# A change to a kernel

A Trainium2 kernel in Tile for eight cores. Each change is traced through the code before it is run; then its result is given, and at the end why.

## The inputs

From the reference program:

~~~python
D_MODEL = 2048
BATCH = 1
SEQ = 256
DEPTH = 1
DILATED_GROUPS = ((128, 1), (512, 4), (2048, 16))
N_ATTN_GROUPS = len(DILATED_GROUPS)
HEADS_PER_GROUP = 4
HEAD_DIM = 128
N_ATTN_HEADS = N_ATTN_GROUPS * HEADS_PER_GROUP
QKV_W = N_ATTN_HEADS * HEAD_DIM
ATTN_OUT = HEADS_PER_GROUP * HEAD_DIM
REL_BUCKETS = 32
REL_MAX_DIST = 2048
D_INNER = 2 * D_MODEL
SSM_HEAD_DIM = 64
SSM_HEADS = D_INNER // SSM_HEAD_DIM
SSM_GROUPS = 8
HEADS_PER_SSM_GROUP = SSM_HEADS // SSM_GROUPS
D_STATE = 128
CONV_K = 4
CHUNK = 128
CONV_DIM = D_INNER + 2 * SSM_GROUPS * D_STATE
D_FF = ((8 * D_MODEL // 3 + 255) // 256) * 256
SPLITS = (QKV_W, QKV_W, QKV_W, D_INNER, CONV_DIM, SSM_HEADS, D_MODEL, D_MODEL)
N_IN = sum(SPLITS)
EPS = 1e-6
kernel_name = "hybrid_dilated_attn_ssd_gated_block"
_drawn_inputs = setup_float32
def setup_float32(seed: int = 0) -> dict:
    key = jax.random.key(0)
    ks = jax.random.split(key, 24)
    f32 = jnp.float32
    def nrm(k, shape, s):
        return jax.random.normal(k, shape, f32) * s
    dt0 = jnp.exp(jax.random.uniform(ks[10], (DEPTH, SSM_HEADS), f32)
                  * (math.log(0.1) - math.log(0.001)) + math.log(0.001))
    return {
        "x": nrm(ks[0], (BATCH, SEQ, D_MODEL), 1.0),
        "c": nrm(ks[1], (BATCH, D_MODEL), 1.0),
        "rel_bias": nrm(ks[2], (REL_BUCKETS, N_ATTN_HEADS), 0.5),
        "norm1_w": 1.0 + nrm(ks[3], (DEPTH, D_MODEL), 0.05),
        "norm2_w": 1.0 + nrm(ks[4], (DEPTH, D_MODEL), 0.05),
        "w_mod": nrm(ks[5], (DEPTH, D_MODEL, 6 * D_MODEL), D_MODEL ** -0.5),
        "b_mod": nrm(ks[6], (DEPTH, 6 * D_MODEL), 0.01),
        "w_in": nrm(ks[7], (DEPTH, D_MODEL, N_IN), D_MODEL ** -0.5),
        "conv_w": nrm(ks[8], (DEPTH, CONV_K, CONV_DIM), CONV_K ** -0.5),
        "conv_b": nrm(ks[9], (DEPTH, CONV_DIM), 0.01),
        "dt_bias": dt0 + jnp.log(-jnp.expm1(-dt0)),
        "a_log": jnp.log(jax.random.uniform(ks[11], (DEPTH, SSM_HEADS), f32, 1.0, 16.0)),
        "d_skip": 1.0 + nrm(ks[12], (DEPTH, SSM_HEADS), 0.1),
        "ssm_norm_w": 1.0 + nrm(ks[13], (DEPTH, D_INNER), 0.05),
        "w_attn_proj": nrm(ks[14], (DEPTH, ATTN_OUT, D_MODEL), ATTN_OUT ** -0.5),
        "w_ssm_proj": nrm(ks[15], (DEPTH, D_INNER, D_MODEL), D_INNER ** -0.5),
        "w_out": nrm(ks[16], (DEPTH, D_MODEL, D_MODEL), D_MODEL ** -0.5),
        "w_ffn_in": nrm(ks[17], (DEPTH, D_MODEL, 2 * D_FF), D_MODEL ** -0.5),
        "w_ffn_out": nrm(ks[18], (DEPTH, D_FF, D_MODEL), D_FF ** -0.5),
        "final_norm_w": 1.0 + nrm(ks[19], (D_MODEL,), 0.05),
    }
def setup_float32(seed=0):
    import zlib
    import numpy as np
    out = dict(_drawn_inputs(seed))
    spreads = {}
    factors = {'b_mod': 3.679, 'conv_b': 8.0, 'd_skip': 4.319, 'ssm_norm_w': 3.217}
    for name, (base, spread) in spreads.items():
        noise = np.random.default_rng([zlib.crc32(name.encode()), seed]).standard_normal(out[name].shape)
        drawn = base * np.exp(spread * noise) if base else spread * noise
        out[name] = __import__('jax').numpy.asarray(drawn.astype(out[name].dtype))
    for name, factor in factors.items():
        out[name] = (out[name] * factor).astype(out[name].dtype)
    return out
def setup_inputs():
    return {k: jnp.asarray(v).astype(jnp.bfloat16) for k, v in setup_float32(0).items()}
~~~

## The kernel

This version passes the check below. Parts that the changes do not touch are left out, as marked.

~~~python
import math
import ml_dtypes
import numpy as np
import concourse.bass as bass
from concourse import mybir
F32 = mybir.dt.float32
BF = mybir.dt.bfloat16
ACT = mybir.ActivationFunctionType
ALU = mybir.AluOpType
AX = mybir.AxisListType
GROUPS = [list(range(8))]
P = 128
D = 2048
S = 256
NK = D // P
DFF = 5632
FL = DFF // 8
EPS = 1e-6
NEG = -1e30
OFF_K, OFF_V, OFF_Z, OFF_X = 1536, 3072, 4608, 8704
OFF_B, OFF_C, OFF_DT, OFF_GA, OFF_GS = 12800, 13824, 14848, 14912, 16960
def input_shard_spec():
# ... lines 23 to 51 left out
def kernel(tc, ins, outs):
    nc = tc.nc
    V, A, G, T = nc.vector, nc.scalar, nc.gpsimd, nc.tensor
# ... lines 55 to 61 left out
    LN_SET, SILU_SET = "natural_log_exp_and_others", "silu_and_others"
    order_by_hand = tc.manual_schedule(engines={mybir.EngineType.PE, mybir.EngineType.Activation, mybir.EngineType.DVE, mybir.EngineType.Pool})
    def kview(ap):
        return ap.rearrange("(k p) n -> p k n", p=P)
    def bc(ap, shape):
        return ap.to_broadcast(list(shape))
# ... lines 68 to 73 left out
    ):
        def wtile(shape, name):
            return wp.tile(shape, BF, name=name, tag="w")
        def acc(shape=(P, 512), dt=F32):
            return pacc.tile(list(shape), dt, name="acc", tag="acc")
        def misc(shape=(P, 512), dt=F32):
            return pmisc.tile(list(shape), dt, name="misc", tag="misc")
        def sb(shape, dt, name):
            return sp.tile(list(shape), dt, name=name)
        def rs_(shape, dt, name, tag, bufs):
            return sp.tile(list(shape), dt, name=name, tag=tag, bufs=bufs)
# ... lines 85 to 88 left out
        FIRST = {"xn", "junk", "junk2", "zb", "ebc", "tabf", "tabb", "bvec", "cn", "bm", "vb", "row", "cT", "ss", "r1", "ce", "n1", "rb"}
        SECOND = {"M", "CE", "yg", "sq", "rs", "zs", "xdt", "xdec", "st", "bn"}
        def eb(shape, dt, name):
            pool = pools["e0"] if name in FIRST else pools["e1"] if name in SECOND else ep
            return pool.tile(list(shape), dt, name=name)
        def er(shape, dt, name, bufs, tag=None):
            pool = pools["e0"] if name in FIRST else pools["e1"]
            return pool.tile(list(shape), dt, name=name, tag=tag or name, bufs=bufs)
        loads = []
        limit = [8000]
        def sync_dep(i, prev):
            tc.add_manual_dep(
                i.ins,
                prev.ins.name,
                mybir.DependencyInfo(mybir.DependencyClass.Sync, mybir.DependencyReason.DATA),
                reason="bounded load queue",
            )
        def ld(out_ap, in_ap):
            i = nc.sync.dma_start(out=out_ap, in_=in_ap)
            n = math.prod(in_ap.shape) * 2 / 334
            if in_ap.shape[-1] < 256:
                n *= min(9, 256 / in_ap.shape[-1])
            left = limit[0] - n
            for prev, m in reversed(loads):
                left -= m
                if left < 0:
                    sync_dep(i, prev)
                    break
            loads.append((i, n))
        def load(name, src, step=4, tile=None):
            n = src.shape[0] // P
            t = wtile([P, n, src.shape[1]], name) if tile is None else tile
            v = kview(src)
            for s in range(0, n, step):
                ld(t[:, s:s + step, :], v[:, s:s + step, :])
            return t
        def cols(w, base, mul, n):
            return w[:, bass.ds(pid * mul + base, n)]
        cn = eb([32, P], BF, "cn")
        A.dma_start(out=cn[0:16, :], in_=ins["c"][0, :].rearrange("(k p) -> k p", p=P))
        A.dma_start(out=cn[16:32, :], in_=ins["norm1_w"][0, :].rearrange("(k p) -> k p", p=P))
# ... lines 130 to 135 left out
        def ldx(hf):
            for b in range(2):
                ld(xn[:, hf, b * 1024:(b + 1) * 1024], ins["x"][0, hf * P:(hf + 1) * P, b * 1024:(b + 1) * 1024])
# ... lines 139 to 165 left out
        wa = sb([P, 4, 256], BF, "wa")
        ld(wa[:], kview(ins["w_attn_proj"][0]))
        wm[2] = load("wm2", cols(w_mod, 2 * D, 256, 256))
        ws = [load(f"ws{i}", ins["w_ssm_proj"][0, 2048 * i:2048 * (i + 1), :]) for i in range(2)]
# ... lines 170 to 174 left out
        KF = (3, 3, 3, 3, 2, 2)
        KR = ((0, 64), (64, P), (192, P), (320, P), (448, P), (576, P))
        wf = []
        wfo = []
        def load_ffn(i, after={}):
            t = wtile([P, KF[i], 2 * FL], f"wf{i}")
            for kk in range(KF[i]):
                k = len(wf)
                for c, src in enumerate((gsrc, usrc)):
                    ld(t[:, kk, c * FL:(c + 1) * FL], src[:, k, :])
                    if 2 * kk + c in after:
                        sync_dep(loads[-1][0], after[2 * kk + c])
                wf.append(t[:, kk, :])
        def load_ffn_out(i):
            t = wtile([P, 2, D], f"wfo{i}")
            for s in range(2):
                r, n = KR[2 * i + s]
                ld(t[0:n, s, :], ins["w_ffn_out"][0, r:r + n, :])
                wfo.append(t[0:n, s, :])
# ... lines 194 to 232 left out
        def transpose(out_ap, in_ap):
            n = in_ap.shape[0]
            T.transpose(out_ap, in_ap, ident[0:n, 0:n])
# ... lines 236 to 244 left out
        def gemv_part(i, k0, k1):
            for k in range(k0, k1):
                if k < 2:
                    V.tensor_scalar(gv[:, k % 2, :], wm[i][:, k, :], ca32[:, k:k + 1], None, op0=ALU.mult)
                else:
                    V.scalar_tensor_tensor(gv[:, k % 2, :], wm[i][:, k, :], ca32[:, k:k + 1], gv[:, k % 2, :], op0=ALU.mult, op1=ALU.add)
        def gemv_mm():
            ps = acc()
            for t in range(2):
                for e in range(2):
                    T.matmul(ps[:, t:t + 1], lhsT=gv[:, e, t * P:(t + 1) * P], rhs=onef[:, 0:1], start=(t == 0 and e == 0), stop=(t == 1 and e == 1))
            return ps
        def gemv_out(i, ps):
            V.tensor_tensor(modo[:, i, :], ps[:, 0:2], bmT[:, :, i], op=ALU.add)
        modo = sb([P, 6, 2], F32, "modo")
        def mod_gemv(i):
            ps = acc()
            for k in range(NK):
                for t in range(2):
                    T.matmul(ps[:, t:t + 1], lhsT=wm[i][:, k, t * P:(t + 1) * P], rhs=ca[:, k:k + 1], start=(k == 0 and t == 0), stop=(k == NK - 1 and t == 1))
            V.tensor_tensor(modo[:, i, :], ps[:, 0:2], bmT[:, :, i], op=ALU.add)
        ss = eb([P, 2, 4], F32, "ss")
        r1 = eb([P, 2], F32, "r1")
        H = D // 4
        pts = [misc((P, 4, S), BF) for _ in range(4)]
        def stats_sum(hf):
            for b in range(2):
                junk = er([P, H], BF, "junk", 2)
                lo = 2 * b * H
                A.activation(junk[:], xn[:, hf, lo:lo + H], ACT.Square, accum_out=ss[:, hf, 2 * b:2 * b + 1])
                junk2 = er([P, H], BF, "junk2", 2)
                V.scalar_tensor_tensor(junk2[:], xn[:, hf, lo + H:lo + 2 * H], 1.0, xn[:, hf, lo + H:lo + 2 * H], op0=ALU.mult, op1=ALU.mult, accum_out=ss[:, hf, 2 * b + 1:2 * b + 2])
            A.copy(xo_n[:, hf, :], xn[:, hf, bass.ds(pid * 256, 256)])
            V.tensor_reduce(out=ss[:, hf, 0:1], in_=ss[:, hf, :], axis=AX.X, op=ALU.add)
            A.activation(r1[:, hf:hf + 1], ss[:, hf, 0:1], ACT.Ln, scale=1.0 / D, bias=epsc[:, 0:1])
            A.activation(r1[:, hf:hf + 1], r1[:, hf:hf + 1], ACT.Exp, scale=-0.5)
        def stats_scale(hf):
            for b in range(4):
                bs = slice(b * H, (b + 1) * H)
                V.tensor_scalar(xn[:, hf, bs], xn[:, hf, bs], r1[:, hf:hf + 1], None, op0=ALU.mult)
        def turn(hf):
            for k in range(NK):
                transpose(pts[k // 4][:, k % 4, hf * P:(hf + 1) * P], xn[:, hf, k * P:(k + 1) * P])
        def gather(dst, src, pattern, kind="repeat", stream=None):
            with tc.collective(replica_groups=GROUPS, shared_outs=[dst], sems=1, stream=stream) as cc:
                (recv,) = cc.sems
                inc = cc.remote_dma_broadcast_einops(dst, src, remote_sem=recv, **{kind: pattern})
                cc.wait_inc(recv, inc, acquire=[dst])
        AG2 = "R p f -> S p R f"
        A2A = "R p S f -> S p R f"
        G.affine_select(out=sel[:], in_=sel[:], pattern=[[-1, 8], [0, P]], compare_op=ALU.not_equal, fill=1.0, base=0, channel_multiplier=1)
        G.affine_select(out=sel[:], in_=sel[:], pattern=[[-1, 8], [0, P]], compare_op=ALU.not_equal, fill=1.0, base=-32, channel_multiplier=1)
        ca = sb([P, 16], BF, "ca")
        ce = eb([P, 16], F32, "ce")
        A.activation(ce[:], cT[:], ACT.Exp, scale=-1.0)
        V.tensor_scalar(ce[:], ce[:], 1.0, None, op0=ALU.add)
        V.reciprocal(ce[:], ce[:])
        V.tensor_tensor(ca32[:], cT[:], ce[:], op=ALU.mult)
# ... lines 303 to 305 left out
        for g in range(3):
            ps = acc()
            T.matmul(ps[0:1, :], lhsT=tabf[:, g:g + 1], rhs=ebc[:, g, :], start=True, stop=True)
            bps.append(ps)
        stats_sum(0)
        for g in range(3):
            A.copy(bvec[:, g, :], bps[g][0:1, bass.ds(half * -128 + 128, 384)])
        stats_scale(0)
        turn(0)
        stats_sum(1)
        pt = acc((P, 1024), BF)
        for t in range(2):
            transpose(pt[:, 6 * t:6 * t + 6], bm[:, t * P:(t + 1) * P])
# ... lines 319 to 321 left out
        mod_gemv(0)
        inc0 = cc0.remote_dma_broadcast_einops(mod_all[:], modo[:, 0:2, :].rearrange("p i t -> p (i t)"), remote_sem=cc0.sems[0], repeat=AG2)
        cc0.wait_inc(cc0.sems[0], inc0, acquire=[mod_all[:]])
        c0.__exit__(None, None, None)
        q_src = rs_([P, 8, 2, S], BF, "q_src", "q8a", 1)
        q_all = rs_([P, 8, 2, S], BF, "q_all", "q8b", 1)
        at_all = sb([P, 8, P], BF, "at_all")
        y_all = rs_([P, 2, 8, 4, P], BF, "y_all", "xx", 1)
        c1 = tc.collective(replica_groups=GROUPS, shared_outs=[q_all[:], at_all[:], y_all[:, 0], y_all[:, 1]], sems=4)
        cc1 = c1.__enter__()
        G.dma_start(out=row2[:, 256:512], in_=ins["b_mod"][:, bass.ds(pid * 256 + 5 * D, 256)])
# ... lines 333 to 335 left out
        bscr = nc.dram_tensor("bias_scratch", [1, 1152], BF)
        G.dma_start(out=bscr[:, :], in_=bvec[:].rearrange("p g i -> p (g i)"))
        L = eb([P, 8, 2, P], BF, "L")
# ... lines 339 to 341 left out
        def bias_read():
            for g in range(3):
                G.dma_start(out=braw[:, g, :], in_=bass.AP(bscr, g * 384, [[1, P], [1, S]]))
        turn(1)
        vT = sb([P, 6, 8], F32, "vT")
        vps = acc((P, 1024), BF)
        for i in range(6):
            transpose(vps[:, 8 * i:8 * i + 8], vb[:, i * P:(i + 1) * P])
        rb = eb([P, 24], F32, "rb")
        rpt = acc()
        T.matmul(rpt[:, 0:24], lhsT=oneb[0:1, :], rhs=row[:], start=True, stop=True)
        rps = rpt[:, 0:24]
        sc1 = eb([P, 8, 2], F32, "sc1")
        V.scalar_tensor_tensor(sc1[:], mod_all[:, :, 2:4], 1.0, n1[:].rearrange("p (r t) -> p r t", t=2), op0=ALU.add, op1=ALU.mult)
        hT = sb([P, NK, S], BF, "hT")
        for k in range(NK):
            s_ap = sc1[:, k // 2, k % 2:k % 2 + 1]
            b_ap = mod_all[:, k // 2, k % 2:k % 2 + 1]
            if (k // 4) % 2:
                A.activation(hT[:, k, :], pts[k // 4][:, k % 4, :], ACT.Identity, scale=s_ap, bias=b_ap)
            else:
                V.tensor_scalar(hT[:, k, :], pts[k // 4][:, k % 4, :], s_ap, b_ap, op0=ALU.mult, op1=ALU.add)
        KO = [k for a, b in zip(range(0, 4), range(4, 8)) for k in (a, b)]
        KO += [8 + k for k in KO]
        def proj(ps_ap, lhs, rhs=None, nk=NK):
            for k in range(nk):
                T.matmul(ps_ap, lhsT=lhs(k), rhs=(hT[:, k, :] if rhs is None else rhs(k)), start=(k == 0), stop=(k == nk - 1))
        dps, xps = acc(), [acc(), acc()]
        V.tensor_copy(vT[:].rearrange("p a b -> p (a b)"), vps[:, 0:48])
        V.tensor_copy(rb[:], rps[:, 0:24])
        for n, k in enumerate(KO):
            for i in range(2):
                T.matmul(xps[i][:, 0:S], lhsT=wx[0][:, k, i * P:(i + 1) * P], rhs=hT[:, k, :], start=(n == 0), stop=(n == NK - 1))
        for k in range(NK):
            for c in range(2):
                T.matmul(dps[:, 8 * c:8 * c + 8], lhsT=hT[:, k, c * P:(c + 1) * P], rhs=wdt[:, k, :], start=(k == 0 and c == 0), stop=(k == NK - 1 and c == 1))
        dsk = eb([P, 4], F32, "dsk")
        ea = eb([P, 8], F32, "ea")
# ... lines 380 to 385 left out
        def conv_tap(i, ps):
            A.activation(cacc[:, i, :], ps[:, 0:S], ACT.Identity, scale=vT[:, i, 3:4], bias=vT[:, i, 4:5])
        def conv_taps(i, ps):
            for j in (2, 1, 0):
                n = 3 - j
                V.scalar_tensor_tensor(cacc[:, i, n:], ps[:, 0:S - n], vT[:, i, j:j + 1], cacc[:, i, n:], op0=ALU.mult, op1=ALU.add)
        def conv_silu(i):
            A.activation(xbc[:, i, :], cacc[:, i, :], ACT.Silu)
# ... lines 394 to 399 left out
        dtx = eb([P, 2, 8], F32, "dtx")
        V.tensor_tensor(dtx[:], dps[:, 0:16].rearrange("p (c h) -> p c h", c=2), bc(rb[:, 0:8].unsqueeze(1), [P, 2, 8]), op=ALU.add)
        dtn = eb([P, 2, 8], F32, "dtn")
        V.scalar_tensor_tensor(dtn[:], dtx[:], -1.0, dtx[:], op0=ALU.mult, op1=ALU.min)
# ... lines 404 to 410 left out
        def x_block(i):
            ps = acc()
            if i < 4:
                proj(ps[:, 0:S], lambda k: wx[i // 2][:, k, (i % 2) * P:(i % 2) * P + P])
            else:
                proj(ps[:, 0:S], lambda k: wbc[:, k, i - 4, :])
            return ps
        conv_silu(0)
        conv_taps(1, xps[1])
        V.scalar_tensor_tensor(dt[:], dtx[:], 0.0, dtn[:], op0=ALU.max, op1=ALU.add)
        dA = eb([P, 2, 8], F32, "dA")
        V.scalar_tensor_tensor(dA[:], dt[:], -1.0, bc(ea[:].unsqueeze(1), [P, 2, 8]), op0=ALU.mult, op1=ALU.mult)
# ... lines 423 to 430 left out
        conv_silu(2)
        ps = misc()
        T.matmul(ps[:, 0:16], lhsT=tri[:], rhs=dA[:].rearrange("p c h -> p (c h)"), start=True, stop=True)
        T.matmul(ps[:, 16:24], lhsT=onef[:], rhs=dA[:, 0, :], start=True, stop=True)
        ac = eb([P, 3, 8], F32, "ac")
        V.tensor_copy(ac[:].rearrange("p c h -> p (c h)"), ps[:, 0:24])
        ps = misc()
        for c in range(2):
            T.matmul(ps[0:8, c * P:(c + 1) * P], lhsT=dA[:, c, :], rhs=tri[:], start=True, stop=True)
        V.tensor_copy(stk[0:8, :], ps[0:8, 0:S])
        V.tensor_tensor(stk[32:40, :], ps[0:8, 0:S], stk[0:8, :], op=ALU.subtract)
        dts = eb([P, 8], F32, "dts")
        V.tensor_tensor(dts[:], ac[:, 2, :], ac[:, 0, :], op=ALU.subtract)
        conv_taps(3, p3)
        V.tensor_tensor(L[64:128, :, :, :], bc(stk[0:64, :].rearrange("p (c s) -> p c s", c=2).unsqueeze(1), [64, 8, 2, P]), bc(nsel[:].unsqueeze(2), [64, 8, 2, P]), op=ALU.mult)
# ... lines 446 to 448 left out
        conv_taps(4, p4)
        bps = misc()
        for g in range(2):
            T.matmul(bps[:, g * S:(g + 1) * S], lhsT=anti[:], rhs=braw[:, g, :], start=True, stop=True)
        A.copy(bias[:, 0:2, :].rearrange("p g s -> p (g s)"), bps[:])
        bps = misc()
        T.matmul(bps[:, 0:S], lhsT=anti[:], rhs=braw[:, 2, :], start=True, stop=True)
        A.copy(bias[:, 2, :], bps[:, 0:S])
        p5 = x_block(5)
        conv_tap(5, p5)
# ... lines 459 to 461 left out
        def z_block(i, at_k=None, f=None):
            ps = acc()
            for k in range(NK):
                T.matmul(ps[:, 0:S], lhsT=wz[i // 2][:, k, (i % 2) * P:(i % 2) * P + P], rhs=hT[:, k, :], start=(k == 0), stop=(k == NK - 1))
                if k == at_k:
                    f()
            return ps
        M = eb([P, 8, 2, P], BF, "M")
        CE = eb([P, 8, P], BF, "CE")
        cbm = eb([P, 2, P], BF, "cbm")
        def edecay(q):
            ps = misc()
            for j in range(4):
                T.matmul(ps[:, j * P:(j + 1) * P], lhsT=L[0:64, 4 * q + j, 0, :], rhs=stk[0:64, P:S], start=True, stop=True)
            ex = er([P, 4, P], BF, "ex", 2)
            A.activation(ex[:].rearrange("p h l -> p (h l)"), ps[:], ACT.Exp)
            V.tensor_tensor(CE[:, 4 * q:4 * q + 4, :], ex[:], bc(xbc[:, 5, P:S].unsqueeze(1), [P, 4, P]), op=ALU.mult)
        def decay(hp):
            ps = misc()
            for hh in range(2):
                for c in range(2):
                    o = (2 * hh + c) * P
                    T.matmul(ps[:, o:o + P], lhsT=L[:, 2 * hp + hh, c, :], rhs=stk[:, c * P:(c + 1) * P], start=True, stop=True)
            neg = er([P, 512], F32, "neg", 1)
            A.activation(neg[:], ps[:], ACT.Relu, scale=-1.0)
            hs = slice(2 * hp, 2 * hp + 2)
            em = er([P, 2, S], BF, "em", 2)
            A.activation(em[:].rearrange("p h l -> p (h l)"), neg[:], ACT.Exp, scale=-1.0)
            V.tensor_tensor(M[:, hs, :, :].rearrange("p h c l -> p h (c l)"), em[:], bc(cbm[:].rearrange("p c l -> p (c l)").unsqueeze(1), [P, 2, S]), op=ALU.mult)
        def q_block(j):
            ps = acc()
            for k in range(NK):
                T.matmul(ps[:, 0:S], lhsT=wq[j // 2][:, k, (j % 2) * P:(j % 2) * P + P], rhs=hT[:, k, :], start=(k == 0), stop=(k == NK - 1))
            for k in range(2):
                T.matmul(ps[:, S:2 * S], lhsT=w9[:, k, j * P:(j + 1) * P], rhs=hq[:, k, :], start=(k == 0), stop=(k == 1))
            return ps
        def q_out(j, ps):
            V.tensor_copy(q_src[:, 2 * j, :, :].rearrange("p a s -> p (a s)"), ps[:])
            V.tensor_copy(q_src[:, 2 * j + 1, :, :], q_src[:, 2 * j, :, :])
# ... lines 501 to 506 left out
        q1 = q_block(1)
        ps = misc()
        for c in range(2):
            T.matmul(ps[:, c * P:(c + 1) * P], lhsT=xbc[:, 4, c * P:(c + 1) * P], rhs=xbc[:, 5, c * P:(c + 1) * P], start=True, stop=True)
# ... lines 511 to 517 left out
        for c in range(2):
            pt = misc((P, 1024), BF)
            for i in range(4):
                transpose(pt[:, i * P:(i + 1) * P], xbc[:, i, c * P:(c + 1) * P])
# ... lines 522 to 531 left out
        q_out(3, q3)
        f4 = lambda t: t.rearrange("p r a s -> p r (a s)")
        iq_ = cc1.remote_dma_broadcast_einops(f4(q_all[:]), f4(q_src[:]), remote_sem=cc1.sems[0], rearrange=A2A)
        cc1.wait_inc(cc1.sems[0], iq_, acquire=[q_all[:]])
        decay(2)
# ... lines 537 to 541 left out
        st = eb([P, 512], BF, "st")
        ps = misc()
        T.matmul(ps[:], lhsT=bn[:], rhs=xdec[:], start=True, stop=True)
        V.tensor_copy(st[:], ps[:])
        yg = eb([P, 4, S], F32, "yg")
        sq = eb([P, 4, S], BF, "sq")
        def z_act(i, ps):
            A.activation(zs[:, i, :], ps[:, 0:S], ACT.Silu)
        def y_mm(i):
            ps = misc()
            for hh in range(2):
                h = 2 * i + hh
                o = ps[64 * hh:64 * hh + 64, :]
                hc = slice(h * 64, h * 64 + 64)
                T.matmul(o[:, 0:P], lhsT=xdt[:, 0, hc], rhs=M[:, h, 0, :], start=True, stop=False)
                T.matmul(o[:, P:S], lhsT=xdt[:, 1, hc], rhs=M[:, h, 1, :], start=False, stop=False)
                T.matmul(o[:, P:S], lhsT=st[:, hc], rhs=CE[:, h, :], start=False, stop=True)
            V.scalar_tensor_tensor(yg[:, i, :], xbc[:, i, :], dsk[:, i:i + 1], ps[:, 0:S], op0=ALU.mult, op1=ALU.add)
        def y_out(i):
            V.tensor_tensor(yg[:, i, :], yg[:, i, :], zs[:, i, :], op=ALU.mult)
            A.activation(sq[:, i, :], yg[:, i, :], ACT.Square)
        z_act(0, zp0)
        zp1 = z_block(1)
# ... lines 565 to 576 left out
        def logits():
            for g in range(3):
                lps = misc()
                T.matmul(lps[:, 0:S], lhsT=qT[:, g, :], rhs=q_all[:, 3 + g, 0, :], start=True, stop=True)
                V.scalar_tensor_tensor(lg[:, g, :], lps[:, 0:S], 1.0 / math.sqrt(P), bias[:, g, :], op0=ALU.mult, op1=ALU.add)
        zp3 = z_block(3, 8, logits)
        y_mm(3)
# ... lines 584 to 587 left out
        mx = sb([P, 1], F32, "mx")
        V.tensor_reduce(out=mx[:], in_=lgf, axis=AX.X, op=ALU.max)
        V.tensor_scalar(mx[:], mx[:], -1.0, None, op0=ALU.mult)
        vn = sb([P, 6, P], BF, "vn")
        pt = misc((P, 1024), BF)
        for b in range(4):
            transpose(pt[:, b * P:(b + 1) * P], q_all[:, 6 + b // 2, 0, (b % 2) * P:(b % 2) * P + P])
        vps2 = misc()
        for b in range(2):
            for r in range(8):
                T.matmul(vps2[:, b * P:(b + 1) * P], lhsT=q_all[:, r, 1, b * P:(b + 1) * P], rhs=ident[:], start=(r == 0), stop=(r == 7))
        gt = sb([P, 2, 2, S], F32, "gt")
        def gate_mm(w, t, at_k=None, f=None):
            ps = acc()
            for k in range(NK):
                T.matmul(ps[:, 0:S], lhsT=w[:, k, t * P:(t + 1) * P], rhs=hT[:, k, :], start=(k == 0), stop=(k == NK - 1))
                if k == at_k:
                    f()
            return ps
        at = sb([P, P], BF, "at")
        def attn_out():
            ops = misc()
            for b in range(6):
                T.matmul(ops[:, 0:P], lhsT=vn[:, b, :], rhs=pT[:, b, :], start=(b == 0), stop=(b == 5))
            V.tensor_copy(at[:], ops[:, 0:P])
            iy_.append(cc1.remote_dma_broadcast_einops(at_all[:], at[:], remote_sem=cc1.sems[1], repeat=AG2))
        def gate_act(gi, t, ps):
            A.activation(gt[:, gi, t, :], ps[:, 0:S], ACT.Tanh, scale=0.5)
        sps = misc()
        def group_sum():
            for i in range(4):
                T.matmul(sps[:, 0:S], lhsT=oneb[:], rhs=sq[:, i, :], start=(i == 0), stop=(i == 3))
        g10 = gate_mm(wgs, 0, 1, group_sum)
        rs = eb([P, S], F32, "rs")
        A.activation(rs[:], sps[:, 0:S], ACT.Ln, scale=1.0 / 512, bias=epsc[:, 0:1])
        A.activation(rs[:], rs[:], ACT.Exp, scale=-0.5)
        yT = sb([P, 2, 4, P], BF, "yT")
        iy_ = []
        for h in range(2):
            hs = slice(h * P, (h + 1) * P)
            for i in range(4):
                V.scalar_tensor_tensor(yT[:, h, i, :], yg[:, i, hs], vT[:, i, 5:6], rs[:, hs], op0=ALU.mult, op1=ALU.mult)
            iy_.append(cc1.remote_dma_broadcast_einops(y_all[:, h].rearrange("p r i f -> p r (i f)"), yT[:, h].rearrange("p i f -> p (i f)"), remote_sem=cc1.sems[2 + h], repeat=AG2))
        sm = sb([P, 1], F32, "sm")
        pn = sb([P, 6, P], BF, "pn")
        pnf = pn[:].rearrange("p b d -> p (b d)")
        A.activation(pnf, lgf, ACT.Exp, bias=mx[:], accum_out=sm[:])
        A.preload_act_table_set(SILU_SET)
        V.reciprocal(sm[:], sm[:])
# ... lines 637 to 641 left out
        pT = sb([P, 6, P], BF, "pT")
        pt = misc((P, 1024), BF)
        for b in range(6):
            transpose(pt[:, b * P:(b + 1) * P], pn[:, b, :])
        V.tensor_copy(pT[:].rearrange("p b d -> p (b d)"), pt[:, 0:768])
        gate_act(1, 1, g11)
        g00 = gate_mm(wga, 0, 7, attn_out)
        for h in range(2):
            cc1.wait_inc(cc1.sems[2 + h], iy_[h], acquire=[y_all[:, h]])
        cc1.wait_inc(cc1.sems[1], iy_[2], acquire=[at_all[:]])
        c1.__exit__(None, None, None)
        gate_act(0, 0, g00)
        g01 = gate_mm(wga, 1)
        gate_act(0, 1, g01)
        A.preload_act_table_set(LN_SET)
        second.__exit__(None, None, None)
        early.__exit__(None, None, None)
        late = tc.sbuf_pool(name="late", bufs=1, reuse_waits="tile")
        lp = late.__enter__()
        def lb(shape, dt, name):
            return lp.tile(list(shape), dt, name=name)
        def lr(shape, dt, name, bufs, tag=None):
            return lp.tile(list(shape), dt, name=name, tag=tag or name, bufs=bufs)
        def fold(dst):
            ps = acc()
            for r in range(8):
                T.matmul(ps[:, 0:S], lhsT=ident[:], rhs=dst[:, r, :], start=(r == 0), stop=(r == 7))
            return ps
        ma = [lr([P, 8, S], BF, f"ma{h}", 2, tag="g4") for h in range(2)]
        sh_all = lb([P, 8, 2], F32, "sh_all")
        uh_ = rs_([P, 2, 8, S], BF, "uh", "q8b", 1)
        uh = [uh_[:, h, :, :] for h in range(2)]
        q2a = [lb([8, P], F32, f"q2a{h}") for h in range(2)]
        c2 = tc.collective(replica_groups=GROUPS, shared_outs=[ma[0][:], ma[1][:], sh_all[:], uh[0], uh[1], q2a[0][:], q2a[1][:]], sems=7)
        cc2 = c2.__enter__()
        def send2(i, dst, src, pattern=AG2):
            inc = cc2.remote_dma_broadcast_einops(dst, src, remote_sem=cc2.sems[i], repeat=pattern)
            return lambda: cc2.wait_inc(cc2.sems[i], inc, acquire=[dst])
        ag = lb([P, 2, S], F32, "ag")
        gemv_part(2, 0, 16)
        g1h = lb([P, 2], F32, "g1h")
        xo = lb([P, 2, S], F32, "xo")
        pt = misc((P, 1024), BF)
        for t in range(2):
            for hf in range(2):
                transpose(pt[:, t * S + hf * P:t * S + hf * P + P], xo_n[:, hf, t * P:(t + 1) * P])
        A.copy(xo[:].rearrange("p t s -> p (t s)"), pt[:, 0:512])
        mg = lb([P, 2, 2, P], BF, "mg")
        mt = lb([P, 2, 2, P], F32, "mt")
        waits = []
        for h in range(2):
            hs = slice(h * P, (h + 1) * P)
            for t in range(2):
                ps = acc()
                for n, (i, r) in enumerate([(i, r) for r in range(8) for i in range(4)]):
                    k = 4 * r + i
                    T.matmul(ps[:, 0:P], lhsT=ws[k // 16][:, k % 16, t * P:(t + 1) * P], rhs=y_all[:, h, r, i, :], start=(n == 0), stop=(n == 31))
                if h == 0 and t == 0:
                    for tt in range(2):
                        aps = acc()
                        for j in range(4):
                            T.matmul(aps[:, 0:S], lhsT=wa[:, j, tt * P:(tt + 1) * P], rhs=at_all[:, 2 * j:2 * j + 2, :].rearrange("p a b -> p (a b)"), start=(j == 0), stop=(j == 3))
                        V.scalar_tensor_tensor(ag[:, tt, :], gt[:, 0, tt, :], 1.0, aps[:, 0:S], op0=ALU.add, op1=ALU.mult)
                if h == 1 and t == 0:
                    gemv_out(2, gemv_mm())
                    V.tensor_scalar(g1h[:], modo[:, 2, :], 0.5, None, op0=ALU.mult)
                V.scalar_tensor_tensor(mt[:, h, t, :], gt[:, 1, t, hs], 1.0, ps[:, 0:P], op0=ALU.add, op1=ALU.mult)
                V.tensor_tensor(mg[:, h, t, :], mt[:, h, t, :], ag[:, t, hs], op=ALU.add)
            waits.append(send2(h, ma[h][:], mg[:, h].rearrange("p t f -> p (t f)")))
            if h == 0:
                mod_gemv(3)
                waits.append(send2(2, sh_all[:], modo[:, 3, :]))
        for w in waits:
            w()
        rowb = lb([P, 512], F32, "rowb")
        def rowb_part():
            ps = misc()
            T.matmul(ps[:], lhsT=oneb[0:1, :], rhs=row2[:], start=True, stop=False)
            for e in range(2):
                T.matmul(ps[:, 256:512], lhsT=onef[:], rhs=gv[:, e, :], start=False, stop=(e == 1))
            V.tensor_copy(rowb[:], ps[:])
        x2 = lb([P, 2, S], F32, "x2")
        up = lb([P, 2, 2, P], BF, "up")
        sq2 = lb([P, 2, S], BF, "sq2")
        q2r = lb([1, 2, P], F32, "q2r")
        s2 = lb([P, 2], F32, "s2")
        waits = []
        x2n = lb([P, 2, 256], F32, "x2n")
        def x2n_part(h):
            ps = misc()
            for t in range(2):
                T.matmul(ps[:, t * P:(t + 1) * P], lhsT=x2[:, t, h * P:(h + 1) * P], rhs=identf[:], start=True, stop=True)
            return lambda: V.tensor_copy(x2n[:, h, :], ps[:, 0:256])
        r2 = lb([P, S], F32, "r2")
        def r2_half(h):
            hs = slice(h * P, (h + 1) * P)
            ps = misc()
            T.matmul(ps[:, 0:P], lhsT=onef[0:8, :], rhs=q2a[h][:], start=True, stop=True)
            A.activation(r2[:, hs], ps[:, 0:P], ACT.Ln, scale=1.0 / D, bias=epsc[:, 0:1])
            A.activation(r2[:, hs], r2[:, hs], ACT.Exp, scale=-0.5)
        mod_gemv(4)
        s2_op = V.scalar_tensor_tensor(s2[:], modo[:, 4, :], 1.0, vT[:, 0:2, 6], op0=ALU.add, op1=ALU.mult)
        def w_out(h, t, at_n=None, f=None):
            hs = slice(h * P, (h + 1) * P)
            ps = acc()
            for n, (kt, r) in enumerate([(kt, r) for kt in range(2) for r in range(8)]):
                T.matmul(ps[:, 0:P], lhsT=wo[:, 2 * r + kt, t * P:(t + 1) * P], rhs=ma[h][:, r, kt * P:(kt + 1) * P], start=(n == 0), stop=(n == 15))
                if n == at_n:
                    f()
            V.scalar_tensor_tensor(x2[:, t, hs], ps[:, 0:P], g1h[:, t:t + 1], xo[:, t, hs], op0=ALU.mult, op1=ALU.add)
            i = V.tensor_scalar(up[:, h, t, :], x2[:, t, hs], s2[:, t:t + 1], None, op0=ALU.mult)
            A.activation(sq2[:, t, hs], x2[:, t, hs], ACT.Square)
            return i
        def send_u(h):
            waits.append(send2(3 + h, uh[h], up[:, h].rearrange("p t f -> p (t f)")))
        def q2_part(h):
            hs = slice(h * P, (h + 1) * P)
            ps = misc()
            for t in range(2):
                T.matmul(ps[:, 0:P], lhsT=oneb[:], rhs=sq2[:, t, hs], start=(t == 0), stop=(t == 1))
            V.tensor_copy(q2r[:, h, :], ps[0:1, 0:P])
            waits.append(send2(5 + h, q2a[h][:], q2r[:, h, :], "R p f -> S (R p) f"))
            send_u(h)
        w_out(0, 0)
        late_op = w_out(0, 1)
        for i in range(1, 6):
            load_ffn(i, {0: s2_op, 3: late_op} if i == 1 else {})
        limit[0] = 5000
        for i in range(3):
            load_ffn_out(i)
        wm[5] = load("wm5", cols(w_mod, 5 * D, 256, 256))
        w_out(1, 0, 11, lambda: q2_part(0))
        w_out(1, 1)
        waits[0]()
        waits[1]()
        r2_half(0)
        x2n_out = [x2n_part(0)]
        q2_part(1)
        x2n_out.append(x2n_part(1))
        for w in waits[2:]:
            w()
        c2.__exit__(None, None, None)
        h2 = lb([P, NK, S], BF, "h2")
        KA = 5
        def h2_part(k, h0, h1):
            tmp = lr([P, 2, P], F32, "h2t", 3)
            for h in range(h0, h1):
                V.tensor_tensor(tmp[:, h, :], uh[h][:, k // 2, (k % 2) * P:(k % 2) * P + P], r2[:, h * P:(h + 1) * P], op=ALU.mult)
            A.activation(h2[:, k, h0 * P:h1 * P], tmp[:, h0:h1, :].rearrange("p h f -> p (h f)"), ACT.Identity, bias=sh_all[:, k // 2, k % 2:k % 2 + 1])
        order = ["G0", "G1", "G4", "MX", "U0", "U1", "G2", "G3", "U2", "U3", "U4"]
        cpos = {"MX": 640}
        for i in range(5):
            cpos[f"G{i}"] = i * P
            cpos[f"U{i}"] = 768 + i * P
        banks = [acc(), misc(), acc(), misc(), acc(), misc()]
        where = {b: (banks[n // 2], (n % 2) * S) for n, b in enumerate(order)}
        KS = 13
        def ffn_mm(b, k, h0=0, h1=2):
            bank, o = where[b]
            n = order.index(b)
            T.matmul(bank[:, o + h0 * P:o + h1 * P], lhsT=wf[k][:, cpos[b]:cpos[b] + P], rhs=h2[:, k, h0 * P:h1 * P], start=(k == 0 and h0 == 0 and n % 2 == 0), stop=(k == NK - 1 and (n % 2 == 1 or n == 10)))
        for h in range(2):
            for k in range(KA):
                if h == 0 and k == KA - 2:
                    r2_half(1)
                if h == 0 and k == 0:
                    x2n_out[0]()
                if h == 0 and k == 1:
                    x2n_out[1]()
                if h == 1 or k == 0:
                    for kk in (range(KA) if h == 0 else (k,)):
                        h2_part(kk, h, h + 1)
                for b in order:
                    ffn_mm(b, k, h, h + 1)
        A.preload_act_table_set(SILU_SET)
        for k in range(KA, NK):
            h2_part(k, 0, 2)
            if k < KS:
                for b in order:
                    ffn_mm(b, k)
        for n in range(0, 11, 2):
            for k in range(KS, NK):
                for b in order[n:n + 2]:
                    ffn_mm(b, k)
        aT = lb([P, 6, S], BF, "aT")
        def ps_of(b, lo, n):
            bank, o = where[b]
            return bank[lo:lo + n, o:o + S]
        sg = lb([P, 6, S], F32, "sg")
        def silu(i, lo, b, blo):
            A.activation(sg[lo:lo + 64, i, :], ps_of(b, blo, 64), ACT.Silu)
        silu(0, 64, "G0", 0)
        silu(1, 0, "G0", 64)
        silu(1, 64, "G1", 0)
        silu(2, 0, "G1", 64)
        silu(4, 64, "G4", 0)
        silu(5, 0, "G4", 64)
        silu(5, 64, "MX", 0)
        silu(2, 64, "G2", 0)
        silu(3, 0, "G2", 64)
        silu(3, 64, "G3", 0)
        silu(4, 0, "G3", 64)
        V.tensor_tensor(aT[0:64, 0, :], sg[64:128, 0, :], ps_of("MX", 64, 64), op=ALU.mult)
        for i in range(1, 6):
            V.tensor_tensor(aT[:, i, :], sg[:, i, :], ps_of(f"U{i - 1}", 0, P), op=ALU.mult)
        A.preload_act_table_set(LN_SET)
        xx = rs_([P, 4, 8, 256], BF, "fx", "xx", 1)
        xs = [xx[:, h] for h in range(2)]
        xd = [xx[:, 2 + h] for h in range(2)]
        def ffn_out(h, q):
            ps = (acc, misc)[q % 2]()
            for k in range(6):
                n = KR[k][1]
                T.matmul(ps[:], lhsT=aT[0:n, k, h * P:(h + 1) * P], rhs=wfo[k][:, q * 512:(q + 1) * 512], start=(k == 0), stop=(k == 5))
            (A.copy if q % 2 else V.tensor_copy)(xs[h][:, 2 * q:2 * q + 2, :].rearrange("p s f -> p (s f)"), ps[:])
        pay = [lb([P, 258], BF, f"pay{h}") for h in range(2)]
        fa = [lr([P, 8, 258], BF, f"fa{h}", 2, tag="g4") for h in range(2)]
        res_ = rs_([P, 2, 8, 256], BF, "res", "q8a", 1)
        def final_fold(h):
            f = fold(xd[h])
            x3 = lr([P, 256], F32, "x3", 2)
            V.tensor_tensor(x3[:], f[:, 0:256], rowb[:, 256:512], op=ALU.mult)
            V.tensor_tensor(x3[:], x3[:], x2n[:, h, :], op=ALU.add)
            j3 = lr([P, 256], BF, "j3", 2)
            s3p = lr([P, 1], F32, "s3p", 2)
            A.activation(j3[:], x3[:], ACT.Square, accum_out=s3p[:])
            V.tensor_tensor(pay[h][:, 0:256], x3[:], rowb[:, 0:256], op=ALU.mult)
            V.tensor_copy(pay[h][:, 256:257], s3p[:])
            V.tensor_tensor(pay[h][:, 257:258], s3p[:], pay[h][:, 256:257], op=ALU.subtract)
        def final_store(h):
            s3 = lr([P, 1], F32, "s3", 2)
            V.tensor_reduce(out=s3[:], in_=fa[h][:, :, 256:258], axis=AX.XY, op=ALU.add)
            r3 = lr([P, 1], F32, "r3", 2)
            A.activation(r3[:], s3[:], ACT.Ln, scale=1.0 / D, bias=epsc[:, 0:1])
            A.activation(r3[:], r3[:], ACT.Exp, scale=-0.5)
            res = res_[:, h, :, :]
            for a, b, c in ((0, 3, 4), (4, 7, 8)):
                V.tensor_scalar(res[:, a:b, :], fa[h][:, a:b, 0:256], r3[:], None, op0=ALU.mult)
                A.activation(res[:, b:c, :], fa[h][:, b:c, 0:256], ACT.Copy, scale=r3[:])
                nc.sync.dma_start(out=out[0, h * P:(h + 1) * P, a * 256:c * 256], in_=res[:, a:c, :].rearrange("p r c -> p (r c)"))
        with tc.collective(replica_groups=GROUPS, shared_outs=[xd[0], xd[1], fa[0][:], fa[1][:]], sems=4) as cc:
            sems = list(cc.sems)
            def send(i, dst, src, **kind):
                inc = cc.remote_dma_broadcast_einops(dst, src, remote_sem=sems[i], **kind)
                cc.wait_inc(sems[i], inc, acquire=[dst])
            ffn_out(0, 0)
            gemv_part(5, 0, 6)
            ffn_out(0, 1)
            ffn_out(0, 2)
            gemv_part(5, 6, 11)
            ffn_out(0, 3)
            send(0, xd[0], xs[0], rearrange=A2A)
            ffn_out(1, 0)
            gemv_part(5, 11, 16)
            ffn_out(1, 1)
            ffn_out(1, 2)
            rowb_part()
            ffn_out(1, 3)
            send(1, xd[1], xs[1], rearrange=A2A)
            final_fold(0)
            send(2, fa[0][:], pay[0][:], repeat=AG2)
            final_fold(1)
            send(3, fa[1][:], pay[1][:], repeat=AG2)
            final_store(0)
            final_store(1)
        late.__exit__(None, None, None)
~~~

## The check

Each version is built for the chip and then run in the instruction-level simulator with its race detector on. The run must end, and the outputs must be finite and agree with the reference within bounds. A version can fail by a data race, a semaphore race, a deadlock, NaN or inf, wrong values, a read of memory that it has not written, or a refusal by the build. The simulator fills memory that was never written with NaN and refuses most reads of bytes that still belong to an earlier tile. Tile gives a tile its slot at its first write; tiles of one tag take their slots in the order in which the code first writes them, while other ready work may be reordered; a deadlock over slots is found when the kernel is built.

## Change 1, to the kernel above

~~~diff
--- before.py
+++ after.py
@@ -689,24 +689,32 @@
         mg = lb([P, 2, 2, P], BF, "mg")
         mt = lb([P, 2, 2, P], F32, "mt")
         waits = []
+        def w_ssm(h, t):
+            ps = acc()
+            for n, (i, r) in enumerate([(i, r) for r in range(8) for i in range(4)]):
+                k = 4 * r + i
+                T.matmul(ps[:, 0:P], lhsT=ws[k // 16][:, k % 16, t * P:(t + 1) * P], rhs=y_all[:, h, r, i, :], start=(n == 0), stop=(n == 31))
+            return ps
+        def merge(h, t, ps):
+            hs = slice(h * P, (h + 1) * P)
+            V.scalar_tensor_tensor(mt[:, h, t, :], gt[:, 1, t, hs], 1.0, ps[:, 0:P], op0=ALU.add, op1=ALU.mult)
+            V.tensor_tensor(mg[:, h, t, :], mt[:, h, t, :], ag[:, t, hs], op=ALU.add)
         for h in range(2):
-            hs = slice(h * P, (h + 1) * P)
-            for t in range(2):
-                ps = acc()
-                for n, (i, r) in enumerate([(i, r) for r in range(8) for i in range(4)]):
-                    k = 4 * r + i
-                    T.matmul(ps[:, 0:P], lhsT=ws[k // 16][:, k % 16, t * P:(t + 1) * P], rhs=y_all[:, h, r, i, :], start=(n == 0), stop=(n == 31))
-                if h == 0 and t == 0:
-                    for tt in range(2):
-                        aps = acc()
-                        for j in range(4):
-                            T.matmul(aps[:, 0:S], lhsT=wa[:, j, tt * P:(tt + 1) * P], rhs=at_all[:, 2 * j:2 * j + 2, :].rearrange("p a b -> p (a b)"), start=(j == 0), stop=(j == 3))
-                        V.scalar_tensor_tensor(ag[:, tt, :], gt[:, 0, tt, :], 1.0, aps[:, 0:S], op0=ALU.add, op1=ALU.mult)
-                if h == 1 and t == 0:
-                    gemv_out(2, gemv_mm())
-                    V.tensor_scalar(g1h[:], modo[:, 2, :], 0.5, None, op0=ALU.mult)
-                V.scalar_tensor_tensor(mt[:, h, t, :], gt[:, 1, t, hs], 1.0, ps[:, 0:P], op0=ALU.add, op1=ALU.mult)
-                V.tensor_tensor(mg[:, h, t, :], mt[:, h, t, :], ag[:, t, hs], op=ALU.add)
+            if h == 0:
+                sps2 = [w_ssm(0, t) for t in range(2)]
+                for t in range(2):
+                    aps = acc()
+                    for j in range(4):
+                        T.matmul(aps[:, 0:S], lhsT=wa[:, j, t * P:(t + 1) * P], rhs=at_all[:, 2 * j:2 * j + 2, :].rearrange("p a b -> p (a b)"), start=(j == 0), stop=(j == 3))
+                    V.scalar_tensor_tensor(ag[:, t, :], gt[:, 0, t, :], 1.0, aps[:, 0:S], op0=ALU.add, op1=ALU.mult)
+                    merge(0, t, sps2[t])
+            else:
+                for t in range(2):
+                    ps = w_ssm(1, t)
+                    if t == 0:
+                        gemv_out(2, gemv_mm())
+                        V.tensor_scalar(g1h[:], modo[:, 2, :], 0.5, None, op0=ALU.mult)
+                    merge(1, t, ps)
             waits.append(send2(h, ma[h][:], mg[:, h].rearrange("p t f -> p (t f)")))
             if h == 0:
                 mod_gemv(3)
@@ -759,18 +767,20 @@
             ps = misc()
             for t in range(2):
                 T.matmul(ps[:, 0:P], lhsT=oneb[:], rhs=sq2[:, t, hs], start=(t == 0), stop=(t == 1))
-            V.tensor_copy(q2r[:, h, :], ps[0:1, 0:P])
+            qi = V.tensor_copy(q2r[:, h, :], ps[0:1, 0:P])
             waits.append(send2(5 + h, q2a[h][:], q2r[:, h, :], "R p f -> S (R p) f"))
             send_u(h)
+            return qi
         w_out(0, 0)
-        late_op = w_out(0, 1)
+        w_out(0, 1)
+        late_op = []
+        w_out(1, 0, 11, lambda: late_op.append(q2_part(0)))
         for i in range(1, 6):
-            load_ffn(i, {0: s2_op, 3: late_op} if i == 1 else {})
+            load_ffn(i, {0: s2_op, 3: late_op[0]} if i == 1 else {})
         limit[0] = 5000
         for i in range(3):
             load_ffn_out(i)
         wm[5] = load("wm5", cols(w_mod, 5 * D, 256, 256))
-        w_out(1, 0, 11, lambda: q2_part(0))
         w_out(1, 1)
         waits[0]()
         waits[1]()
@@ -804,13 +814,13 @@
             for k in range(KA):
                 if h == 0 and k == KA - 2:
                     r2_half(1)
-                if h == 0 and k == 0:
-                    x2n_out[0]()
                 if h == 0 and k == 1:
                     x2n_out[1]()
                 if h == 1 or k == 0:
                     for kk in (range(KA) if h == 0 else (k,)):
                         h2_part(kk, h, h + 1)
+                        if h == 0 and kk == 1:
+                            x2n_out[0]()
                 for b in order:
                     ffn_mm(b, k, h, h + 1)
         A.preload_act_table_set(SILU_SET)
@@ -854,6 +864,13 @@
                 n = KR[k][1]
                 T.matmul(ps[:], lhsT=aT[0:n, k, h * P:(h + 1) * P], rhs=wfo[k][:, q * 512:(q + 1) * 512], start=(k == 0), stop=(k == 5))
             (A.copy if q % 2 else V.tensor_copy)(xs[h][:, 2 * q:2 * q + 2, :].rearrange("p s f -> p (s f)"), ps[:])
+        def ffn_out_last():
+            for e, (pool, eng) in enumerate(((acc, V.tensor_copy), (misc, A.copy))):
+                ps = pool()
+                for k in range(6):
+                    n = KR[k][1]
+                    T.matmul(ps[:, 0:256], lhsT=aT[0:n, k, P:S], rhs=wfo[k][:, 1536 + e * 256:1792 + e * 256], start=(k == 0), stop=(k == 5))
+                eng(xs[1][:, 6 + e, :], ps[:, 0:256])
         pay = [lb([P, 258], BF, f"pay{h}") for h in range(2)]
         fa = [lr([P, 8, 258], BF, f"fa{h}", 2, tag="g4") for h in range(2)]
         res_ = rs_([P, 2, 8, 256], BF, "res", "q8a", 1)
@@ -863,14 +880,11 @@
             V.tensor_tensor(x3[:], f[:, 0:256], rowb[:, 256:512], op=ALU.mult)
             V.tensor_tensor(x3[:], x3[:], x2n[:, h, :], op=ALU.add)
             j3 = lr([P, 256], BF, "j3", 2)
-            s3p = lr([P, 1], F32, "s3p", 2)
-            A.activation(j3[:], x3[:], ACT.Square, accum_out=s3p[:])
+            A.activation(j3[:], x3[:], ACT.Square, accum_out=pay[h][:, 256:258].bitcast(F32))
             V.tensor_tensor(pay[h][:, 0:256], x3[:], rowb[:, 0:256], op=ALU.mult)
-            V.tensor_copy(pay[h][:, 256:257], s3p[:])
-            V.tensor_tensor(pay[h][:, 257:258], s3p[:], pay[h][:, 256:257], op=ALU.subtract)
         def final_store(h):
             s3 = lr([P, 1], F32, "s3", 2)
-            V.tensor_reduce(out=s3[:], in_=fa[h][:, :, 256:258], axis=AX.XY, op=ALU.add)
+            V.tensor_reduce(out=s3[:], in_=fa[h][:, :, 256:258].bitcast(F32), axis=AX.XY, op=ALU.add)
             r3 = lr([P, 1], F32, "r3", 2)
             A.activation(r3[:], s3[:], ACT.Ln, scale=1.0 / D, bias=epsc[:, 0:1])
             A.activation(r3[:], r3[:], ACT.Exp, scale=-0.5)
@@ -895,9 +909,9 @@
             gemv_part(5, 11, 16)
             ffn_out(1, 1)
             ffn_out(1, 2)
+            ffn_out_last()
+            send(1, xd[1], xs[1], rearrange=A2A)
             rowb_part()
-            ffn_out(1, 3)
-            send(1, xd[1], xs[1], rearrange=A2A)
             final_fold(0)
             send(2, fa[0][:], pay[0][:], repeat=AG2)
             final_fold(1)
~~~

### Trace

1. The hunks, in order.
   - Merge loop: `w_ssm` and `merge` replace the inline loop. For `h == 0` two `acc` tiles (`sps2`) stay open across the two `aps` tiles. It touches tag `acc` and `y_all`, `ag`, `mt`, `mg`.
   - `q2_part` returns its `V.tensor_copy`. `w_out(1, 0, 11, ...)` moves above the `load_ffn` loop, and `late_op[0]` is now that copy.
   - `x2n_out[0]()` moves from before the first `h2_part` to after `h2_part(1, 0, 1)`. It touches tag `misc`.
   - `ffn_out_last` splits block q = 3 of half 1 into 256 columns in `acc` and 256 in `misc`.
   - `final_fold`/`final_store`: the fp32 square sum goes straight into columns 256:258 of the bf16 `pay`, and is read from `fa` through `bitcast(F32)`. `s3p` goes.
   - `rowb_part()` moves after `send(1, ...)`.

2. Slot counts, since the pool lines are left out. `pts` holds four 2 KiB `misc` tiles (4·256·2 bytes), written by `turn(0)` and read only after `turn(1)`, so `misc` has at least 4. The FFN keeps three `acc` and three `misc` tiles open, `banks = [acc(), misc(), acc(), misc(), acc(), misc()]`, each accumulated until k = 15, so `acc` has at least 3. Eight banks leave `acc` 3 or 4.

3. Could the merge loop deadlock over `acc`? PE, ACT, DVE and Pool follow code order. PE writes `sps2[0]`, `sps2[1]`, `aps`(0): three slots. `aps`(1) is a fourth. With 3 slots it takes `aps`(0)'s, whose last reader is the `ag[:, 0]` operation. On DVE that operation needs only `aps`(0), already issued. With 2 slots `aps`(0) would wait on a merge that needs `aps`(0), but step 2 excludes 2. No cycle.

4. Values in that loop. Matmul n runs 0 to 31 with `k = 4 * r + i`, `start` at 0 and `stop` at 31, as before. `merge(0, 0)` reads `ag[:, 0, 0:128]`, written by the line just above it; `merge(0, 1)` reads `ag[:, 1]`, likewise. For `h == 1`, `merge(1, t)` reads columns 128:256 of `ag`, written on both t trips of h = 0. `gemv_mm` follows `w_ssm(1, 0)` as in the old order, so `g1h` is written before `w_out` uses it. All of `mg[:, h]` precedes `send2(h, ...)`.

5. Is `late_op[0]` filled when `load_ffn` reads it? The callback fires at n == 11 of 16, inside `w_out(1, 0)`, which is now above the loop. `q2_part` ends with `return qi`, an instruction as `s2_op` is. `sq2[:, t, 0:128]` comes from `w_out(0, 0)` and `w_out(0, 1)`, both earlier. `waits` still receives sems 5 and 3 first, so `waits[0]()` and `waits[1]()` mean `q2a[0]` and `uh[0]`.

6. Can the later load dependence close a circle? The fourth load of `wf1` waits on the `q2r` copy. That needs `w_out(0, *)` and, through PE order, twelve matmuls of `w_out(1, 0)` on `wo` and `ma[1]`. None reads `wf1`–`wf5`, `wfo` or `wm5`; the loads of `wo` and `ws` stand earlier. The order of first writes in tag `w` is unchanged, and `w_out(1, 1)`, the last reader of `wo`, followed the loads before as now and waits for none of them. The loads start later only.

7. `x2n_out[0]` and `misc`. In order: `r2_half(0)`, `x2n_part(0)`, `q2_part(1)`, `x2n_part(1)`, then three FFN banks, then `r2_half(1)` at k = 3. With 4 slots the third of these FFN banks takes the slot of `x2n_part(0)`, so PE's first pass waits for the moved copy. DVE reaches it after the multiplies for kk = 0 and 1, which need `uh`, `r2` and `tmp` (3 buffers) but no FFN matmul. At kk = 3 `tmp` waits on ACT's kk = 0, which also needs no PE. `x2n_out[1]` is called at k == 1, before `r2_half(1)` takes its slot. The condition `h == 0 and kk == 1` holds once, because h = 0 enters that branch only at k = 0. No cycle and no missed write of `x2n`.

8. `ffn_out_last` by numbers. e = 0: columns 1536:1792 into `xs[1][:, 6, :]`; e = 1: 1792:2048 into `xs[1][:, 7, :]`. The old q = 3 wrote 1536:2048 into rows 6:8, the same map. `aT[0:n, k, P:S]` is half 1, and n = 64 for k = 0 matches `KR`. Each group of six has its own bank, so DVE and ACT read different banks, and neither group's start clears the other's written-bits. The pages give TensorE and these two engines these reads and writes.

9. `rowb_part` after `send(1, ...)`: is anything read early? `gv` is finished by `gemv_part(5, 11, 16)`, earlier on DVE; `rowb` is first read in `final_fold(0)`, the next line. Its PE and DVE work does not feed `xs[1]`, so no core's send waits on it.

10. The bitcast. `pay` columns 256:258 start at byte 512 and are 4 bytes: one fp32, aligned as the Trainium skill's SBUF page requires (a multiple of the element size). In `fa` the row is 258·2 = 516 bytes, so the fp32 step is 129, a whole number; rows start at 512, 1028, …, 4124, all multiples of 4. The view is [128, 8, 1] and the reduction adds eight fp32 sums, one per core. Previously a bf16 head plus residue were added; the new sum is at least as exact.

11. Who writes `pay` before the send? ACT's `accum_out` fills 256:258 and DVE's multiply fills 0:256; these are disjoint bytes, and the send reads all 258 columns as one tile. Both are recorded writers of that tile, so the send waits for both.

12. Could NaN arise? The low half of an fp32, viewed as bf16, can have all exponent bits set, about one in 256. The multicast goes bf16 to bf16, and the DMA page ties changed values to a cast, accumulate or reduce, none of which is present. No arithmetic reads that half as bf16: `final_store` scales only `0:256`. The bits are carried, not computed on.

13. Forecast. No slot cycle, missing write or wrong index was found. The riskiest new access is the fp32 view in `pay`/`fa`, closed by `fa[h][:, :, 256:258].bitcast(F32)` reading back exactly the bytes that `accum_out` wrote. What risk remains is a finiteness test on the raw bf16 payload. The version is expected to pass.

Verdict before the run: it passes the check (chance of passing: 83 in 100).

### Result

The version produced NaN or inf.

~~~text
concourse.bass_interp.WorkerFailure: Worker process crashed during simulation: 1 (exit code 1), 3 (exit code 1), 4 (exit code 1), 5 (exit code 1), 8 (exit code 1)
Worker 1 raised bass_rust.NonfiniteError: pay0_1933 has 1 nan elements, 0.0030281007751937986%
(The other workers' errors are in this exception's `raised`, and on stderr.)
~~~

## Trying a fix

Step 13 left this risk and step 12 gave its odds. Worker 1's `pay0_1933` has one NaN among 128·258 = 33024 bf16 elements, 0.003028%: likely a half of the fp32 sum. The payload must be fp32 throughout, in `pay` and `fa` for both h.

~~~diff
--- before.py
+++ after.py
@@ -872,6 +872,6 @@
                     T.matmul(ps[:, 0:256], lhsT=aT[0:n, k, P:S], rhs=wfo[k][:, 1536 + e * 256:1792 + e * 256], start=(k == 0), stop=(k == 5))
                 eng(xs[1][:, 6 + e, :], ps[:, 0:256])
-        pay = [lb([P, 258], BF, f"pay{h}") for h in range(2)]
-        fa = [lr([P, 8, 258], BF, f"fa{h}", 2, tag="g4") for h in range(2)]
+        pay = [lb([P, 129], F32, f"pay{h}") for h in range(2)]
+        fa = [lr([P, 8, 129], F32, f"fa{h}", 2, tag="g4") for h in range(2)]
         res_ = rs_([P, 2, 8, 256], BF, "res", "q8a", 1)
         def final_fold(h):
@@ -881,9 +881,9 @@
             V.tensor_tensor(x3[:], x3[:], x2n[:, h, :], op=ALU.add)
             j3 = lr([P, 256], BF, "j3", 2)
-            A.activation(j3[:], x3[:], ACT.Square, accum_out=pay[h][:, 256:258].bitcast(F32))
-            V.tensor_tensor(pay[h][:, 0:256], x3[:], rowb[:, 0:256], op=ALU.mult)
+            A.activation(j3[:], x3[:], ACT.Square, accum_out=pay[h][:, 128:129])
+            V.tensor_tensor(pay[h][:, 0:128].bitcast(BF), x3[:], rowb[:, 0:256], op=ALU.mult)
         def final_store(h):
             s3 = lr([P, 1], F32, "s3", 2)
-            V.tensor_reduce(out=s3[:], in_=fa[h][:, :, 256:258].bitcast(F32), axis=AX.XY, op=ALU.add)
+            V.tensor_reduce(out=s3[:], in_=fa[h][:, :, 128:129], axis=AX.XY, op=ALU.add)
             r3 = lr([P, 1], F32, "r3", 2)
             A.activation(r3[:], s3[:], ACT.Ln, scale=1.0 / D, bias=epsc[:, 0:1])
@@ -891,6 +891,6 @@
             res = res_[:, h, :, :]
             for a, b, c in ((0, 3, 4), (4, 7, 8)):
-                V.tensor_scalar(res[:, a:b, :], fa[h][:, a:b, 0:256], r3[:], None, op0=ALU.mult)
-                A.activation(res[:, b:c, :], fa[h][:, b:c, 0:256], ACT.Copy, scale=r3[:])
+                V.tensor_scalar(res[:, a:b, :], fa[h][:, a:b, 0:128].bitcast(BF), r3[:], None, op0=ALU.mult)
+                A.activation(res[:, b:c, :], fa[h][:, b:c, 0:128].bitcast(BF), ACT.Copy, scale=r3[:])
                 nc.sync.dma_start(out=out[0, h * P:(h + 1) * P, a * 256:c * 256], in_=res[:, a:c, :].rearrange("p r c -> p (r c)"))
         with tc.collective(replica_groups=GROUPS, shared_outs=[xd[0], xd[1], fa[0][:], fa[1][:]], sems=4) as cc:
~~~

The send now reads 129 fp32 words. Word 128 is the finite sum; each other word has a finite bf16 value in its high half, so its exponent is not all ones. Rows stay 516 bytes, and the slots of `g4` keep their size. The new risk is `bitcast(BF)` on an fp32 view, which must widen 128 columns to 256 and the row step to 258. A later fault may have been hidden, but the trace found none. Chance of passing: 86 in 100.

The patched version passed the check.

The pass confirms that fp32 declarations for `pay` and `fa` remove the non-finite bf16 element, though not which access tripped the test; the patched version was not run on a chip. The same bytes travel with the same meaning, so the patch only quiets the check and gives up nothing of the change. "The payload must be fp32 throughout" goes too far: the 256 products are still bf16, written and read through `bitcast(BF)`.

## Why change 1 failed

Where the check tests data that is read or sent for finiteness, it does so in the type under which the data is read or sent, so that type has to make every element finite. Before the change, the bf16 head in column 256 and the residue in column 257 were both finite values.

On a chip only the checker objects: source and destination share a dtype, the Trainium skill's DMA page ties casting to differing dtypes, and `final_store` reads those columns only as fp32. Not run there.

The trace in hindsight. Step 12 went wrong. It named the mechanism and the rate, then closed it with "The bits are carried, not computed on". That assumed a test of arithmetic results only, though the check lists NaN or inf apart from wrong values and does not limit it to computed results. Step 13 repeated the mistake: reading the same bytes back as fp32 closes nothing for a test that takes them as bf16, so its forecast of a pass was false.

The rate was also never multiplied out. Each core stores 128 sums in each of two halves, so eight cores store 2048; at one in 256 about eight bad patterns are expected. Once a raw bf16 test was admitted, as step 13 admitted it, a pass was nearly impossible. The errors of the other four crashed workers are not printed; if they are of the same kind, five of eight fits that rate.

Step 11's remark that the send reads all 258 columns as one tile already put those halves before a bf16 reader. The element counts and alignment of step 10 hold; they concern the fp32 view only.

To carry over. When an fp32 value is stored by bitcast inside a tile declared bf16, check whether the columns that hold it are later sent or read as bf16, alone or with the rest of the tile, and multiply the one-in-256 chance of a non-finite low half by the number of values stored.
